# A change to a kernel

A Trainium2 kernel in Tile. Each change is traced through the code before it is run; then its result is given, and at the end why.

## The inputs

From the reference program:

~~~python
D_MODEL = 1024
BATCH = 1
SEQ = 1024
DEPTH = 2
N_MIXERS = 2
CHUNK = 64
NORM_EPS = 1e-6
L2_EPS = 1e-6
GLA_HEADS = 4
GLA_KEY = D_MODEL // 2
GLA_VAL = D_MODEL
GLA_DK = GLA_KEY // GLA_HEADS
GLA_DV = GLA_VAL // GLA_HEADS
GLA_RANK = 16
GLA_TAU = 16.0
GLA_IN = 2 * GLA_KEY + 2 * GLA_VAL + GLA_RANK
GDN_HEAD_DIM = 128
GDN_QK_HEADS = D_MODEL // GDN_HEAD_DIM
GDN_V_HEADS = 2 * GDN_QK_HEADS
GDN_KEY = GDN_QK_HEADS * GDN_HEAD_DIM
GDN_VAL = GDN_V_HEADS * GDN_HEAD_DIM
GDN_CONV = 4
GDN_CONV_CH = 2 * GDN_KEY + GDN_VAL
GDN_IN = GDN_CONV_CH + GDN_VAL + 2 * GDN_V_HEADS
D_FF = -(-8 * D_MODEL // (3 * 256)) * 256
kernel_name = 'gla_gated_deltanet_interleaved_hybrid'
_drawn_inputs = setup_inputs
def setup_inputs(seed: int = 0) -> dict:
    key = jax.random.key(seed)
    ks = jax.random.split(key, 20)
    f32 = jnp.float32
    n_gla = (DEPTH + 1) // 2
    n_gdn = DEPTH // 2
    def dense(k, shape, fan_in):
        return jax.random.normal(k, shape, f32) * fan_in ** -0.5
    def gain(k, shape):
        return 1.0 + 0.01 * jax.random.normal(k, shape, f32)
    x = jax.random.normal(ks[0], (BATCH, SEQ, D_MODEL), f32)
    gla_w_in = dense(ks[1], (n_gla, D_MODEL, GLA_IN), D_MODEL)
    gla_w_gate_up = dense(ks[2], (n_gla, GLA_RANK, GLA_KEY), GLA_RANK)
    gla_b_gate = 0.1 * jax.random.normal(ks[3], (n_gla, GLA_KEY), f32)
    gla_norm_w = gain(ks[4], (n_gla, GLA_DV))
    gla_w_out = dense(ks[5], (n_gla, GLA_VAL, D_MODEL), GLA_VAL)
    gdn_w_in = dense(ks[6], (n_gdn, D_MODEL, GDN_IN), D_MODEL)
    gdn_conv_w = dense(ks[7], (n_gdn, GDN_CONV, GDN_CONV_CH), GDN_CONV)
    gdn_a_log = jnp.log(jax.random.uniform(ks[8], (n_gdn, GDN_V_HEADS), f32, 1.0, 16.0))
    dt = jnp.exp(jax.random.uniform(ks[9], (n_gdn, GDN_V_HEADS), f32,
                                    math.log(1e-3), math.log(1e-1)))
    gdn_dt_bias = dt + jnp.log(-jnp.expm1(-dt))
    gdn_norm_w = gain(ks[10], (n_gdn, GDN_HEAD_DIM))
    gdn_w_out = dense(ks[11], (n_gdn, GDN_VAL, D_MODEL), GDN_VAL)
    mix_norm_w = gain(ks[12], (DEPTH, D_MODEL))
    ffn_norm_w = gain(ks[13], (DEPTH, D_MODEL))
    ffn_w_gate_up = dense(ks[14], (DEPTH, D_MODEL, 2 * D_FF), D_MODEL)
    ffn_w_down = dense(ks[15], (DEPTH, D_FF, D_MODEL), D_FF)
    final_norm_w = gain(ks[16], (D_MODEL,))
    return {
        'x': x,
        'gla_w_in': gla_w_in, 'gla_w_gate_up': gla_w_gate_up, 'gla_b_gate': gla_b_gate,
        'gla_norm_w': gla_norm_w, 'gla_w_out': gla_w_out,
        'gdn_w_in': gdn_w_in, 'gdn_conv_w': gdn_conv_w, 'gdn_a_log': gdn_a_log,
        'gdn_dt_bias': gdn_dt_bias, 'gdn_norm_w': gdn_norm_w, 'gdn_w_out': gdn_w_out,
        'mix_norm_w': mix_norm_w, 'ffn_norm_w': ffn_norm_w,
        'ffn_w_gate_up': ffn_w_gate_up, 'ffn_w_down': ffn_w_down,
        'final_norm_w': final_norm_w,
    }
def setup_inputs(seed=0):
    import zlib
    import numpy as np
    out = dict(_drawn_inputs(seed))
    spreads = {}
    factors = {'gla_norm_w': 26.989,
     'gdn_norm_w': 63.866,
     'mix_norm_w': 3.57,
     'ffn_norm_w': 19.03,
     'final_norm_w': 32.664}
    for name, (base, spread) in spreads.items():
        noise = np.random.default_rng([zlib.crc32(name.encode()), seed]).standard_normal(out[name].shape)
        drawn = base * np.exp(spread * noise) if base else spread * noise
        out[name] = __import__('jax').numpy.asarray(drawn.astype(out[name].dtype))
    for name, factor in factors.items():
        out[name] = (out[name] * factor).astype(out[name].dtype)
    return out
~~~

## The kernel

This version passes the check below. Parts that the changes do not touch are left out, as marked.

~~~python
from contextlib import ExitStack
import numpy as np
import concourse.bass as bass
import concourse.tile as tile
from concourse import bass_utils, mybir
F32 = mybir.dt.float32
F32R = mybir.dt.float32r
I32 = mybir.dt.int32
AF = mybir.ActivationFunctionType
ALU = mybir.AluOpType
PSUM = bass.MemoryType.PSUM
AX = mybir.AxisListType
P = 128
D = 1024
T = 1024
HT = 512
KT = 8
DFF = 2816
EPS = 1e-6
C = 4
# ... lines 21 to 26 stand in the diff
    for h in LEVELS[1:]:
        same = (i[:, None] // (2 * h)) == (i[None, :] // (2 * h))
        parts.append(same & (i[:, None] % (2 * h) < h) & (i[None, :] % (2 * h) >= h))
    reset = np.ones((P, HT))
    reset[:, ::P] = 0
    parts.append(reset)
# ... lines 33 to 41 stand in the diff
        self.dr = ctx.enter_context(tc.tile_pool(name="spill", bufs=1, space=bass.MemoryType.DRAM))
        self.pd = ctx.enter_context(tc.tile_pool(name="pd", bufs=3, space=PSUM))
        self.pp = ctx.enter_context(tc.tile_pool(name="pp", bufs=2, space=PSUM))
        self.pq = ctx.enter_context(tc.tile_pool(name="pq", bufs=3, space=PSUM))
        self.openh(a["x"][0])
        cst = self.cp.tile([P, 2 * P], F32, name="cst")
        nc.sync.dma_start(cst, a["const"][:, 0:2 * P])
        self.ident, self.upper = cst[:, 0:P], cst[:, P:2 * P]
        self.ones = self.cp.tile([P, P], F32, name="ones")
        nc.vector.memset(self.ones, 1.0)
        mix = self.columns("mix", [(a["mix_norm_w"].rearrange("l (k c) -> (l k) c", c=P), 16)])
        self.mixw = [mix[:, 8 * l:8 * l + 8] for l in range(2)]
    def openh(self, src):
        self.hs = self.tc.tile_pool(name="res", bufs=1, side="right", reuse_waits="tile")
# ... lines 56 to 61 left out
    def weightpools(self, es):
        self.wr, self.ws, self.tp = (self.pool(es, *x) for x in (("wraw", 2), ("wsplit", 2), ("units", 2)))
    def mixer(self, stage, l, src, w_out):
        with ExitStack() as es:
            self.xp = self.pool(es, "xmix", 1)
# ... lines 67 to 77 stand in the diff
        nc = self.nc
        n = sum(r for _, r in srcs)
        col = self.cp.tile([P, n], F32, name=f"col_{name}")
        rows = self.cp.tile([P, P], F32, name="rows", tag="rows")
        at = 0
        for src, r in srcs:
            nc.sync.dma_start(rows[at:at + r, :], src)
            at += r
        ps = self.prepps()
# ... lines 87 to 89 left out
    def loadrest(self):
        nc, a = self.nc, self.a
        flat = lambda t: t.rearrange("l (k c) -> (l k) c", c=P)
# ... lines 93 to 95 left out
        self.ffnw = [col[:, 7 + 8 * l:15 + 8 * l] for l in range(2)]
        self.conv = self.columns("conv", [(a["gdn_conv_w"][0].rearrange("s (k c) -> (s k) c", c=P), P)])
        g = self.cp.tile([P, P], F32, name="gtrows", tag="rows")
# ... lines 99 to 104 stand in the diff
        hi = self.ws.tile(shape, F32R, name="whi", tag="whi")
        lo = self.ws.tile(shape, F32R, name="wlo", tag="wlo")
        for sl, src in srcs:
            nc.sync.dma_start(raw[:, :, sl], src)
# ... lines 109 to 111 left out
    def loadcols(self, w, cols):
        v = w.rearrange("(k p) c -> p k c", p=P)
        at, srcs = 0, []
        for s, n in cols:
            srcs.append((slice(at, at + n), v[:, :, s:s + n]))
            at += n
        return self.loadw(srcs, [P, KT, at])
    def lowproj(self, w, c0, n, xs):
        nc = self.nc
        raw = self.wr.tile([P, KT, n], F32, name="raw", tag="raw")
        w2 = self.ws.tile([P, KT, 2 * n], F32R, name="w2", tag="whi")
        nc.sync.dma_start(raw, w.rearrange("(k p) c -> p k c", p=P)[:, :, c0:c0 + n])
        hi = w2[:, :, 0:n]
        nc.scalar.copy(hi, raw)
        nc.gpsimd.tensor_tensor(out=w2[:, :, n:2 * n], in0=raw, in1=hi.bitcast(F32), op=ALU.subtract)
        pss = []
        for x in xs:
            ps = self.dps()
            for k in range(KT):
                for i in ((1, 0) if k else (0, 1)):
                    nc.tensor.matmul(ps[0:n if i else 2 * n, :], hi[:, k, :] if i else w2[:, k, :], x[i][:, k, :],
# ... lines 133 to 140 stand in the diff
    def chan(self, ps, w, c0, x, ks=range(KT)):
        for k in ks:
            self.mm3(ps, [t[:, k, c0:c0 + P] for t in w], [t[:, k, :] for t in x], k == 0, k == ks[-1],
# ... lines 144 to 148 left out
    def rsqrt(self, s, n):
        nc = self.nc
        i = self.sm.tile([P, n], F32, name="rs_i", tag=f"rs_i{n}")
        y = self.sm.tile([P, n], F32, name="rs_y", tag=f"rs_y{n}")
        t = self.sm.tile([P, n], F32, name="rs_t", tag=f"rs_t{n}")
        nc.vector.tensor_scalar(out=i.bitcast(I32), in0=s.bitcast(I32), scalar1=1, scalar2=None,
# ... lines 155 to 164 stand in the diff
        self.nc.vector.tensor_scalar(out=s, in0=ss, scalar1=1.0 / dim, scalar2=EPS, op0=ALU.mult, op1=ALU.add)
        return self.rsqrt(s, n)
    def split(self, hi, lo, ps, w):
        nc = self.nc
        nc.scalar.activation(hi, ps, AF.Copy, scale=w)
        nc.vector.scalar_tensor_tensor(out=lo, in0=ps, scalar=w, in1=hi.bitcast(F32), op0=ALU.mult,
                                       op1=ALU.subtract)
    def normx(self, half, w, pool, scratch, tag="jk"):
# ... lines 173 to 175 left out
        r = self.normr(half, lambda i: scratch.tile([P, HT], F32, name="jk", tag=tag, bufs=2))
        for k in range(KT):
            xn = scratch.tile([P, C, P], F32, name="xn", tag=tag, bufs=2)
            src = self.hh[half][:, :, k * P:(k + 1) * P]
# ... lines 180 to 186 left out
    def normr(self, half, junktile):
        nc = self.nc
        ss = self.sm.tile([P, 2, C], F32, name="nss", tag="nss")
        for t in range(C):
            for i in range(2):
                junk = junktile(i)
                src = self.hh[half][:, t, i * HT:(i + 1) * HT]
# ... lines 194 to 201 left out
    def project(self, w, c0, xs):
        w = self.loadcols(w, [(c0, P)])
        for half, x in enumerate(xs):
            ps = self.dps()
# ... lines 206 to 212 stand in the diff
        return [self.dr.tile([P, T], F32, name=f"act{f}", tag=f"act{f}", bufs=2) for f in range(n)]
    def dps(self):
        return self.pd.tile([P, 512], F32, name="pd", tag="pd")
    def prepps(self):
        return self.pp.tile([P, 512], F32, name="pp", tag="pp")
    def seqps(self):
        return self.pq.tile([P, 512], F32, name="pq", tag="pq")
    def gla(self, es):
        nc, a = self.nc, self.a
        w_in = a["gla_w_in"][0]
        V, S, G, TE = nc.vector, nc.scalar, nc.gpsimd, nc.tensor
        act = self.acts(8)
        if True:
# ... lines 226 to 265 left out
            def late(hd, U):
                for half in range(2):
                    U[half]["r"] = self.tp.tile([P, 2, HT], F32, name="r", tag="sz", bufs=3)
                for i in range(2):
                    for half, ps in self.project(w_in, 2048 + hd * 256 + i * P, xs):
                        S.activation(U[half]["r"][:, i, :], ps, AF.Silu)
# ... lines 272 to 295 left out
                eg = mx.tile([P, HT], F32, name="eg", tag="eg", bufs=2)
# ... lines 297 to 303 left out
                kt = mx.tile([P, HT], F32, name="kt", tag="kt", bufs=2)
                S.copy(kt, ps)
                st = mx.tile([P, C, P], F32, name="st", tag="st", bufs=2)
# ... lines 307 to 358 left out
                    sq = mx.tile([P, 256], F32, name="sq", tag="sq")
# ... lines 360 to 369 left out
            U = [[{}, {}] for _ in range(4)]
# ... lines 371 to 391 left out
    def gdn(self, es):
        nc, a = self.nc, self.a
        w_in = a["gdn_w_in"][0]
        V, S, G, TE = nc.vector, nc.scalar, nc.gpsimd, nc.tensor
        NQ, B = 8, 32
        act = self.acts(16)
        if True:
            with ExitStack() as en:
# ... lines 400 to 407 stand in the diff
            nbx = cp.tile([P, B, B], F32, name="nbx")
            xix = cp.tile([P, 2, 8, B], F32, name="xix")
            tmpx = cp.tile([P, 80], F32, name="tmpx")
            two = cp.tile([2 * B, B], F32, name="two")
# ... lines 412 to 414 left out
            dtb = cp.tile([P, 16], F32, name="dtb")
            G.dma_start(ea, a["gdn_a_log"].to_broadcast([P, 16]))
            G.dma_start(dtb, a["gdn_dt_bias"].to_broadcast([P, 16]))
            S.activation(ea, ea, AF.Exp)
# ... lines 419 to 431 stand in the diff
                beta = tl("beta")
                S.activation(beta, ba[:, :, 0:16], AF.Exp, scale=-1.0)
                V.tensor_scalar(out=beta, in0=beta, scalar1=1.0, scalar2=None, op0=ALU.add)
                V.reciprocal(beta, beta)
# ... lines 436 to 448 left out
                V.scalar_tensor_tensor(out=p, in0=xa, scalar=0.0, in1=p, op0=ALU.max, op1=ALU.add)
                V.tensor_tensor(out=g, in0=p, in1=bc(ea), op=ALU.mult)
                V.tensor_scalar(out=g, in0=g, scalar1=-1.0, scalar2=None, op0=ALU.mult)
                ghi, glo = tl("ghi", F32R), tl("glo", F32R)
# ... lines 453 to 461 stand in the diff
                S.activation(flat(eg), ps[:, 0:P], AF.Exp)
# ... lines 463 to 560 stand in the diff
                xi = xix[:, half].rearrange("p m i -> p (m i)")
# ... lines 562 to 592 stand in the diff
                    nc.sync.dma_start(d2[:, :, :, b, :].rearrange("b p m i -> (b p) m i"), xi[b * B:(b + 1) * B])
# ... lines 594 to 632 stand in the diff
                    first = half == 0 and c == 0
                    hd = 2 * hq
                    if first:
# ... lines 636 to 643 stand in the diff
                            V.scalar_tensor_tensor(out=t, in0=pk[:, h2 * P:(h2 + 1) * P],
                                                   scalar=gt["neg"][:, half * C + c, hd + h2:hd + h2 + 1],
                                                   in1=r["vt"][:, h2, c, :], op0=ALU.mult, op1=ALU.add)
                            rt.append(t)
                        for h2 in range(2):
                            t = mx.tile([P, P], F32, name="ts", tag=f"ts{h2}")
# ... lines 650 to 666 stand in the diff
                            for h2 in range(2):
                                ssl = slice(h2 * P, (h2 + 1) * P)
                                V.scalar_tensor_tensor(out=st[:, ssl], in0=st[:, ssl],
# ... lines 670 to 682 stand in the diff
                            V.scalar_tensor_tensor(out=o[:, c, h2, :], in0=pso, scalar=rqc, in1=ts[h2],
# ... lines 684 to 736 stand in the diff
        self.act = self.acts(NT)
        x = self.normx(0, self.ffnw[l], self.xp, self.tp, "vch")
        w = self.a["ffn_w_gate_up"][l]
        self.part = {}
        for f in range(HEAD):
            pss = []
            for b in range(2):
                ws = self.loadcols(w, [(b * DFF + f * P, P)])
# ... lines 745 to 757 left out
    def prod(self, ps, a, b, first=True):
        n = a[0].shape[1]
        for k in range(n):
            self.mm3(ps, [t[:, k, :] for t in a], [t[:, k, :] for t in b], first and k == 0, k == n - 1,
                     skip_group_check=not first)
# ... lines 763 to 772 left out
    def pool(self, es, name, bufs, **kw):
        return es.enter_context(self.tc.tile_pool(name=name, bufs=bufs, reuse_waits="tile", **kw))
    def operand(self, pool, src, eng, tag="o"):
        hi, lo = (pool.tile(src.shape, F32R, name=tag + n, tag=tag + n) for n in ("hi", "lo"))
        self.nc.scalar.copy(hi, src)
        eng.tensor_tensor(out=lo, in0=src, in1=hi.bitcast(F32), op=ALU.subtract)
        return hi, lo
    def guweights(self, pool, l, f):
        w = self.a["ffn_w_gate_up"][l].rearrange("(k p) c -> p k c", p=P)
        raws = []
        for kh in range(2):
            raw = pool.tile([P, 4, 2, P], F32, name="raw", tag=f"raw{kh}")
# ... lines 785 to 789 left out
    def inputsums(self, l, B):
        nc = self.nc
        V, S, G = nc.vector, nc.scalar, nc.gpsimd
# ... lines 793 to 802 left out
            r = self.normr(1, lambda i: tm.tile([P, HT], F32, name="jk", tag="xn"))
# ... lines 804 to 848 left out
    def gateups(self, l, B):
        nc = self.nc
        V, S, G = nc.vector, nc.scalar, nc.gpsimd
# ... lines 852 to 889 left out
                nc.sync.dma_start(self.act[f][:, 0:HT], p1)
    def outs(self, w, act):
# ... lines 892 to 905 stand in the diff
                    nc.sync.dma_start(x[:, i, :], act[i][:, th * HT:(th + 1) * HT])
                x = self.operand(oo, x, G, "ox")
                for ch in range(2):
# ... lines 909 to 913 left out
    def downs(self, w, act, most=3):
        nc = self.nc
        V, S, G = nc.vector, nc.scalar, nc.gpsimd
# ... lines 917 to 938 left out
                def operand(eng, tag, src):
                    hi, lo = (whole(oo, F32R, tag + x, tag + x) for x in ("hi", "lo"))
                    S.copy(hi, src)
                    eng.tensor_tensor(out=lo, in0=src, in1=hi.bitcast(F32), op=ALU.subtract)
                    return hi, lo
# ... lines 944 to 973 left out
    def final(self, out):
        nc = self.nc
        with self.tc.tile_pool(name="fin", bufs=3) as p, self.tc.tile_pool(name="finc", bufs=1) as c:
# ... lines 977 to 1041 left out
~~~

## The check

Each version is built for the chip and then run in the instruction-level simulator with its race detector on. The run must end, and the outputs must be finite and agree with the reference within bounds. A version can fail by a data race, a semaphore race, a deadlock, NaN or inf, wrong values, a read of memory that it has not written, or a refusal by the build. The simulator fills memory that was never written with NaN and refuses most reads of bytes that still belong to an earlier tile. Tile gives a tile its slot at its first write; tiles of one tag take their slots in the order in which the code first writes them, while other ready work may be reordered; a deadlock over slots is found when the kernel is built.

## Change 1, to the kernel above

~~~diff
--- before.py
+++ after.py
@@ -21,6 +21,7 @@
 LEVELS = (64, 32, 16, 8, 4, 2, 1)
 NT = DFF // P
 HEAD = 3
+MASKED = -65536.0
 def shape_constants():
     i = np.arange(P)
     parts = [np.eye(P), i[:, None] <= i[None, :], i[:, None] > i[None, :]]
@@ -33,9 +34,38 @@
     return np.ascontiguousarray(np.concatenate([p.astype(np.float32) for p in parts], axis=1))
 NMASK = len(LEVELS) - 1
 NCONST = (3 + NMASK) * P + HT
+class Event:
+    at = None
+class Order:
+    def __init__(self):
+        self.clock = 0.0
+    def set(self, e, after=0.0):
+        e.at = self.clock + after
+    def run(self, strands, dense):
+        live = [[g, 0.0] for g in strands]
+        fill = [dense, 0.0]
+        def go(x):
+            r = x[1].at if isinstance(x[1], Event) else x[1]
+            if r is None or r > self.clock:
+                return False
+            v = next(x[0], "end")
+            if v == "end":
+                x[0] = None
+            else:
+                x[1] = v if isinstance(v, Event) else self.clock + (v or 0.0)
+            return True
+        while live or fill[0]:
+            if any(go(x) for x in live):
+                live = [x for x in live if x[0]]
+            elif not (fill[0] and go(fill)):
+                at = [x[1].at if isinstance(x[1], Event) else x[1] for x in live + [fill] if x[0]]
+                at = [t for t in at if t is not None]
+                assert at, "strands wait for one another"
+                self.clock = max(self.clock, min(at)) + 0.01
 class Trunk:
     def __init__(self, ctx, tc, a):
         self.ctx, self.tc, self.nc, self.a = ctx, tc, tc.nc, a
+        self.order = Order()
         nc = tc.nc
         self.cp = ctx.enter_context(tc.tile_pool(name="const", bufs=1))
         self.sm = ctx.enter_context(tc.tile_pool(name="small", bufs=2))
@@ -67,11 +97,11 @@
             self.weightpools(es)
             act = stage(es)
         self.openh(src)
+        self.outs(w_out, act[:4])
         self.xs = self.tc.tile_pool(name="xhalf", bufs=1, reuse_waits="tile")
         self.xp = self.xs.__enter__()
         with ExitStack() as es:
             self.weightpools(es)
-            self.outs(w_out, act[:4])
             self.downs(w_out[4 * P:], act[4:], 2)
             self.ffnhead(l)
     def columns(self, name, srcs):
@@ -99,6 +129,8 @@
         nc.sync.dma_start(g, a["const"][:, 2 * P:3 * P])
         self.gt = self.cp.tile([P, P], F32R, name="gt")
         nc.vector.tensor_copy(self.gt, g)
+        self.cut = self.cp.tile([P, P], F32R, name="cut")
+        nc.vector.tensor_scalar(out=self.cut, in0=self.ident, scalar1=MASKED, scalar2=None, op0=ALU.mult)
     def loadw(self, srcs, shape):
         nc = self.nc
         raw = self.wr.tile(shape, F32, name="raw", tag="raw")
@@ -133,8 +165,16 @@
                                      start=k == 0 and i == 0, stop=k == KT - 1 and i == 0)
             pss.append(ps)
         return pss
+    def mm(self, out, lhsT, rhs, start=True, stop=True, **kw):
+        n = int(np.prod(out.shape[1:]))
+        self.order.clock += n * 0.00044 + 0.003 if lhsT.dtype == F32R else max(n * 0.00169, 0.05) + 0.008
+        self.nc.tensor.matmul(out, lhsT, rhs, start=start, stop=stop, **kw)
+    def turn(self, ps, src):
+        for c in range(C):
+            self.order.clock += 0.11
+            self.nc.tensor.transpose(ps[:, c * P:(c + 1) * P], src(c), self.ident)
     def mm3(self, ps, lhs, rhs, first, last, **kw):
-        mm = self.nc.tensor.matmul
+        mm = self.mm
         mm(ps, lhs[0], rhs[0], start=first, stop=False, **kw)
         mm(ps, lhs[0], rhs[1], start=False, stop=False, **kw)
         mm(ps, lhs[1], rhs[0], start=False, stop=last, **kw)
@@ -155,10 +195,15 @@
                                 op0=ALU.logical_shift_right)
         nc.vector.tensor_scalar(out=y.bitcast(I32), in0=i.bitcast(I32), scalar1=-1, scalar2=0x5f3759df,
                                 op0=ALU.mult, op1=ALU.add)
-        for _ in range(3):
-            nc.vector.tensor_tensor(out=t, in0=y, in1=y, op=ALU.mult)
-            nc.vector.scalar_tensor_tensor(out=t, in0=t, scalar=-0.5, in1=s, op0=ALU.mult, op1=ALU.mult)
-            nc.vector.scalar_tensor_tensor(out=y, in0=t, scalar=1.5, in1=y, op0=ALU.add, op1=ALU.mult)
+        V = nc.vector
+        r = 0.375 ** 0.5
+        V.tensor_tensor(out=t, in0=y, in1=y, op=ALU.mult)
+        V.scalar_tensor_tensor(out=t, in0=t, scalar=r, in1=s, op0=ALU.mult, op1=ALU.mult)
+        V.scalar_tensor_tensor(out=t, in0=t, scalar=-1.25 / r, in1=t, op0=ALU.add, op1=ALU.mult)
+        V.scalar_tensor_tensor(out=y, in0=t, scalar=1.875, in1=y, op0=ALU.add, op1=ALU.mult)
+        V.tensor_tensor(out=t, in0=y, in1=y, op=ALU.mult)
+        V.scalar_tensor_tensor(out=t, in0=t, scalar=-0.5, in1=s, op0=ALU.mult, op1=ALU.mult)
+        V.scalar_tensor_tensor(out=y, in0=t, scalar=1.5, in1=y, op0=ALU.add, op1=ALU.mult)
         return y
     def rstd(self, ss, n, dim):
         s = self.sm.tile([P, n], F32, name="rs_s", tag=f"rs_s{n}")
@@ -206,7 +251,7 @@
             self.chan(ps, w, 0, x)
             yield half, ps
     def gateout(self, pool, ps, w, sz, dst):
-        y = pool.tile([P, HT], F32, name="y", tag="y", bufs=2)
+        y = pool.tile([P, HT], F32, name="y", tag="y")
         self.nc.vector.scalar_tensor_tensor(out=y, in0=ps, scalar=w, in1=sz, op0=ALU.mult, op1=ALU.mult)
         self.nc.sync.dma_start(dst, y)
     def acts(self, n):
@@ -400,8 +445,8 @@
                 sc = self.pool(en, "normx", 1)
                 xs = [self.normx(half, self.mixw[1], self.xp, sc) for half in range(2)]
             self.closeh()
+            cp = self.pool(es, "gdnc", 1, side="right")
             mx = self.pool(es, "gdnm", 1, side="right")
-            cp = self.pool(es, "gdnc", 1, side="right")
             dr = es.enter_context(self.tc.tile_pool(name="gdnd", bufs=2, space=bass.MemoryType.DRAM))
             xt = cp.tile([P, 8, P], F32, name="xt")
             G.memset(xt, 0.0)
@@ -419,13 +464,15 @@
             def bc(t):
                 return t.unsqueeze(1).to_broadcast([P, KT, 16])
             def gates():
+                pls = self.lowproj(w_in, 6 * D, B, xs)
+                yield 2.0
                 ps = self.prepps()
-                for half, pl in enumerate(self.lowproj(w_in, 6 * D, B, xs)):
+                for half, pl in enumerate(pls):
                     low = mx.tile([2 * B, HT], F32, name="low", tag="raw", bufs=2)
                     S.copy(low, pl[0:2 * B, :])
                     for t in range(C):
                         n = half * C + t
-                        TE.matmul(ps[:, n * B:(n + 1) * B], low[:, t * P:(t + 1) * P], two, start=True, stop=True)
+                        self.mm(ps[:, n * B:(n + 1) * B], low[:, t * P:(t + 1) * P], two)
                 ba = ps[:, 0:KT * B].rearrange("p (c n) -> p c n", n=B)
                 tl = lambda nm, dt=F32: cp.tile([P, KT, 16], dt, name=nm, tag=nm)
                 tmp6 = mx.tile([P, 6, KT, 16], F32, name="tmp6", tag="t4")
@@ -453,9 +500,10 @@
                 V.tensor_copy(ghi, g)
                 V.tensor_tensor(out=glo, in0=g, in1=ghi.bitcast(F32), op=ALU.subtract)
                 flat = lambda t: t.rearrange("p c h -> p (c h)")
+                yield 10.0
                 ps = self.prepps()
-                TE.matmul(ps[:, 0:P], self.upper, flat(g), start=True, stop=True)
-                TE.matmul(ps[:, P:2 * P], self.ones, flat(g), start=True, stop=True)
+                self.mm(ps[:, 0:P], self.upper, flat(g))
+                self.mm(ps[:, P:2 * P], self.ones, flat(g))
                 eg, neg, egl, egd = tl("egk"), tl("neg"), tl("egl"), tl("egd")
                 S.copy(flat(egd), ps[:, 0:P])
                 V.tensor_tensor(out=flat(egd), in0=ps[:, P:2 * P], in1=flat(egd), op=ALU.subtract)
@@ -463,98 +511,177 @@
                 S.activation(flat(egl), ps[:, P:2 * P], AF.Exp)
                 S.activation(egd, egd, AF.Exp)
                 V.tensor_scalar(out=neg, in0=eg, scalar1=-1.0, scalar2=None, op0=ALU.mult)
-                return dict(beta=beta, ghi=ghi, glo=glo, eg=eg, neg=neg, egl=egl, egd=egd)
-            def conv(ct, nm, U):
+                gt.update(beta=beta, ghi=ghi, glo=glo, eg=eg, neg=neg, egl=egl, egd=egd)
+                O.set(gated, 4.0)
+            O = self.order
+            events = lambda: [Event() for _ in range(2 * NQ)]
+            gated, keyed, valued, scored, solved, joined, turned, passed, posted, gating = Event(), *(events() for _ in range(9))
+            gt = {}
+            U = [{} for _ in range(2 * NQ)]
+            def project(c0, free):
+                w = self.loadcols(w_in, [(c0, P)])
+                for half, x in enumerate(xs):
+                    if free[half]:
+                        yield free[half]
+                    ps = self.dps()
+                    for k in range(KT):
+                        self.mm3(ps, [t[:, k, :] for t in w], [t[:, k, :] for t in x], k == 0, k == KT - 1)
+                        yield
+                    yield half, ps
+            def feed(work, done):
+                for v in work:
+                    if isinstance(v, tuple):
+                        done(*v)
+                    else:
+                        yield v
+            def before(hq, ev, n):
+                return [ev[2 * (hq - n) + half] if hq >= n else None for half in range(2)]
+            def conv(ct, nm, hq, free, ev):
                 tap = lambda s: self.conv[:, s * 32 + ct:s * 32 + ct + 1]
-                last = None
-                for half, ps in self.project(w_in, ct * P, xs):
-                    U[half][nm] = out = self.tp.tile([P, HT], F32, name=nm, tag=nm[0], bufs=4)
+                raws = []
+                def done(half, ps):
+                    U[2 * hq + half][nm] = out = self.tp.tile([P, HT], F32, name=nm, tag=nm[0], bufs=4)
                     raw = mx.tile([P, HT + 3], F32, name="raw", tag="raw", bufs=2)
+                    raws.append(raw)
                     S.copy(raw[:, 3:], ps)
                     if half == 0:
                         G.memset(raw[:, 0:3], 0.0)
-                        last = raw
                     else:
-                        G.tensor_copy(raw[:, 0:3], last[:, HT:HT + 3])
+                        G.tensor_copy(raw[:, 0:3], raws[0][:, HT:HT + 3])
                     S.activation(out, ps, AF.Copy, scale=tap(3))
                     for s in range(3):
                         V.scalar_tensor_tensor(out=out, in0=raw[:, s:s + HT], scalar=tap(s), in1=out,
                                                op0=ALU.mult, op1=ALU.add)
                     S.activation(out, out, AF.Silu)
-            def late(hq, U):
-                for half in range(2):
-                    U[half]["z"] = self.tp.tile([P, 2, HT], F32, name="sz", tag="sz", bufs=3)
+                    if ev:
+                        O.set(ev[2 * hq + half], 9.0)
+                yield from feed(project(ct * P, free), done)
+            def late(hq):
+                def done(half, ps):
+                    u = U[2 * hq + half]
+                    if i == 0:
+                        u["z"] = self.tp.tile([P, 2, HT], F32, name="sz", tag="sz", bufs=2)
+                    S.activation(u["z"][:, i, :], ps, AF.Silu)
+                    if i:
+                        O.set(gating[2 * hq + half])
                 for i in range(2):
-                    for half, ps in self.project(w_in, 4 * D + hq * 256 + i * P, xs):
-                        S.activation(U[half]["z"][:, i, :], ps, AF.Silu)
+                    yield from feed(project(4 * D + hq * 256 + i * P, before(hq, posted, 1)), done)
+            def dense():
+                for hq in range(NQ):
+                    yield from conv(8 + hq, "k", hq, before(hq, passed, 2), None)
+                    if hq == 0:
+                        yield from gates()
+                    yield from conv(hq, "q", hq, before(hq, passed, 2), keyed)
+                    if hq:
+                        yield from late(hq - 1)
+                    yield from conv(16 + 2 * hq, "v0", hq, before(hq, turned, 1), None)
+                    yield from conv(17 + 2 * hq, "v1", hq, before(hq, turned, 1), valued)
+                yield from late(NQ - 1)
             def cview(t):
                 return t.rearrange("p (c i) -> p c i", c=C)
-            def prep(hq, half, u):
-                q, k = u["q"], u["k"]
-                r = u
-                hc = slice(half * C, (half + 1) * C)
-                sc = lambda nm, n: mx.tile([P, n, C], F32, name=nm, tag=nm, bufs=3)
-                pk, pq = self.prepps(), self.prepps()
-                for c in range(C):
-                    sl = slice(c * P, (c + 1) * P)
-                    TE.matmul(pk[:, sl], k[:, sl], k[:, sl], start=True, stop=True)
-                for c in range(C):
-                    sl = slice(c * P, (c + 1) * P)
-                    TE.transpose(pq[:, sl], q[:, sl], self.ident)
-                s8 = sc("s8", 2)
-                jk = mx.tile([P, 2, C, P // 2], F32, name="jk", tag="raw", bufs=2)
-                for c in range(C):
-                    sl = slice(c * P, (c + 1) * P)
-                    j0, j1 = (jk[:, i].rearrange("p c w -> p (c w)")[:, 0:P] for i in range(2))
-                    S.activation(j0, pq[:, sl], AF.Square, accum_out=s8[:, 0, c:c + 1])
-                    V.scalar_tensor_tensor(out=j1, in0=pk[:, sl], scalar=1.0, in1=self.ident, op0=ALU.mult,
-                                           op1=ALU.mult, accum_out=s8[:, 1, c:c + 1])
-                s8f = s8.rearrange("p a c -> p (a c)")
-                V.tensor_scalar(out=s8f, in0=s8f, scalar1=EPS, scalar2=None, op0=ALU.add)
-                rs = self.rsqrt(s8.rearrange("p a c -> p (a c)"), 2 * C)
-                rsq, rsk = rs[:, 0:C], rs[:, C:2 * C]
-                rq, sk = sc("rq", 1), sc("sk", 1)
-                V.tensor_scalar(out=rq[:, 0, :], in0=rsq, scalar1=P ** -0.5, scalar2=None, op0=ALU.mult)
-                V.tensor_tensor(out=sk[:, 0, :], in0=s8[:, 1, :], in1=rsk, op=ALU.mult)
-                hv = lambda t: t[:, hc, 2 * hq:2 * hq + 2].rearrange("p c h -> p h c")
-                b2, nb2, b2d, egq = sc("b2", 2), sc("nb2", 2), sc("b2d", 2), sc("egq", 2)
-                rb = lambda t: t.unsqueeze(1).to_broadcast([P, 2, C])
+            def norms(hq):
+                ps = self.prepps()
+                us = U[2 * hq:2 * hq + 2]
+                for half in range(2):
+                    for i, nm in enumerate("qk"):
+                        sq = mx.tile([P, C, P], F32, name="sq", tag="t2", bufs=2)
+                        S.activation(sq.rearrange("p c i -> p (c i)"), us[half][nm], AF.Square)
+                        yield 1.5
+                        for c in range(C):
+                            n = half * 8 + i * C + c
+                            self.mm(ps[:, n:n + 1], sq[:, c, :], self.ones[:, 0:1])
+                sc = lambda nm, *n: mx.tile([P, *n], F32, name=nm, tag=nm, bufs=2)
+                s8 = sc("s8", 2, 2, C)
+                flat = s8.rearrange("p a b c -> p (a b c)")
+                V.tensor_scalar(out=flat, in0=ps[:, 0:16], scalar1=EPS, scalar2=None, op0=ALU.add)
+                rs = self.rsqrt(flat, 16).rearrange("p (a b c) -> p a b c", a=2, b=2)
+                rsq, rsk = rs[:, :, 0, :], rs[:, :, 1, :]
+                rq, sk = sc("rq", 2, C), sc("sk", 2, C)
+                V.tensor_scalar(out=rq, in0=rsq, scalar1=P ** -0.5, scalar2=None, op0=ALU.mult)
+                V.tensor_tensor(out=sk, in0=s8[:, :, 1, :], in1=rsk, op=ALU.mult)
+                hv = lambda t: t[:, :, 2 * hq:2 * hq + 2].rearrange("p (a c) h -> p a h c", a=2)
+                rb = lambda t: t.unsqueeze(2).to_broadcast([P, 2, 2, C])
+                b2, nb2, b2d, egq = (sc(nm, 2, 2, C) for nm in ("b2", "nb2", "b2d", "egq"))
                 V.tensor_tensor(out=b2, in0=hv(gt["beta"]), in1=rb(rsk), op=ALU.mult)
                 V.tensor_tensor(out=b2, in0=b2, in1=rb(rsk), op=ALU.mult)
                 V.tensor_scalar(out=nb2, in0=b2, scalar1=-1.0, scalar2=None, op0=ALU.mult)
                 V.tensor_tensor(out=b2d, in0=b2, in1=hv(gt["egd"]), op=ALU.mult)
-                V.tensor_tensor(out=egq, in0=hv(gt["eg"]), in1=rb(rq[:, 0, :]), op=ALU.mult)
-                r.update(rq=rq, b2=b2, b2d=b2d, egq=egq)
+                V.tensor_tensor(out=egq, in0=hv(gt["eg"]), in1=rb(rq), op=ALU.mult)
+                for half, u in enumerate(us):
+                    u.update(rq=rq[:, half], sk=sk[:, half], b2=b2[:, half], nb2=nb2[:, half], b2d=b2d[:, half],
+                             egq=egq[:, half])
+            def prep(n):
+                hq, half = divmod(n, 2)
+                u = U[n]
+                hc = slice(half * C, (half + 1) * C)
+                if n == 0:
+                    yield gated
+                if half == 0:
+                    yield keyed[n]
+                    yield keyed[n + 1]
+                    yield from norms(hq)
+                    yield 4.0
+                if n >= 2:
+                    yield joined[n - 2]
+                q, k = u["q"], u["k"]
                 dec = mx.tile([P, 2, C, P], F32, name="dec", tag="t1")
                 up = self.upper.unsqueeze(1).to_broadcast([P, C, P])
                 for h2 in range(2):
-                    ps = self.prepps()
-                    for i, nm in enumerate(("ghi", "glo")):
+                    rhs = []
+                    for nm in ("ghi", "glo"):
                         gs = gt[nm].bitcast(F32)[:, hc, 2 * hq + h2:2 * hq + h2 + 1].to_broadcast([P, C, P])
                         rh = mx.tile([P, C, P], F32R, name="rh", tag="t2", bufs=2)
                         G.tensor_tensor(out=rh, in0=up, in1=gs, op=ALU.mult)
-                        TE.matmul(ps, self.gt, rh.rearrange("p c i -> p (c i)"), start=i == 0, stop=i == 1)
+                        rhs.append(rh)
+                    yield 3.0
+                    ps = self.prepps()
+                    psv = cview(ps)
+                    self.mm(psv, self.cut, self.gt.unsqueeze(1).to_broadcast([P, C, P]), True, False)
+                    self.mm(psv, self.gt, rhs[0], False, False)
+                    self.mm(psv, self.gt, rhs[1], False, True)
                     S.activation(dec[:, h2].rearrange("p c i -> p (c i)"), ps, AF.Exp)
-                    G.tensor_tensor(out=dec[:, h2], in0=dec[:, h2], in1=up, op=ALU.mult)
-                nt = mx.tile([P, 8, P], F32, name="nt", tag="nt")
-                at = mx.tile([P, 8, P], F32, name="at", tag="at", bufs=2)
+                yield 1.5
+                nt = mx.tile([P, 8, P], F32, name="nt", tag="nt", bufs=2)
+                pk = self.prepps()
+                for c in range(C):
+                    sl = slice(c * P, (c + 1) * P)
+                    self.mm(pk[:, sl], k[:, sl], k[:, sl])
                 for h2 in range(2):
                     for c in range(C):
                         V.scalar_tensor_tensor(out=nt[:, h2 * C + c, :], in0=pk[:, c * P:(c + 1) * P],
-                                               scalar=nb2[:, h2, c:c + 1], in1=dec[:, h2, c, :],
+                                               scalar=u["nb2"][:, h2, c:c + 1], in1=dec[:, h2, c, :],
                                                op0=ALU.mult, op1=ALU.mult)
+                O.set(scored[n], 4.0)
+                u["nt"] = nt
+                yield 2.0
+                if n >= 2:
+                    yield passed[n - 2]
+                u["at"] = at = mx.tile([P, 8, P], F32, name="at", tag="at", bufs=2)
+                ps = self.prepps()
+                for c in range(C):
+                    sl = slice(c * P, (c + 1) * P)
+                    self.mm(ps[:, sl], k[:, sl], q[:, sl])
+                for h2 in range(2):
+                    V.tensor_tensor(out=at[:, h2 * C:(h2 + 1) * C, :], in0=cview(ps), in1=dec[:, h2], op=ALU.mult)
+                yield 2.5
+                yield valued[n]
+                u["vt"] = vt = mx.tile([P, 2, C, P], F32, name="vt", tag="vt", bufs=2)
+                for h2 in range(2):
+                    ps = self.prepps()
+                    self.turn(ps, lambda c: u[f"v{h2}"][:, c * P:(c + 1) * P])
+                    V.tensor_tensor(out=vt[:, h2], in0=cview(ps), in1=u["sk"].unsqueeze(2).to_broadcast([P, C, P]),
+                                    op=ALU.mult)
+                O.set(turned[n], 2.0)
+            def solve(n):
+                half = n % 2
+                yield scored[n]
+                nt = U[n]["nt"]
                 d1 = dr.tile([4, 8, B, B], F32, name="d1", tag="d1")
                 for b in range(4):
                     sb = slice(b * B, (b + 1) * B)
                     nc.sync.dma_start(d1[b].rearrange("p j i -> j p i"), nt[sb, :, sb])
                 for b in range(4):
                     nc.sync.dma_start(nbx[b * B:(b + 1) * B], d1.rearrange("b p j i -> (b p) j i"))
-                ps = self.prepps()
-                for c in range(C):
-                    sl = slice(c * P, (c + 1) * P)
-                    TE.matmul(ps[:, sl], k[:, sl], q[:, sl], start=True, stop=True)
-                for h2 in range(2):
-                    V.tensor_tensor(out=at[:, h2 * C:(h2 + 1) * C, :], in0=cview(ps), in1=dec[:, h2], op=ALU.mult)
                 for b in range(4):
                     sb = slice(b * B, (b + 1) * B)
                     G.memset(nt[sb, :, sb], 0.0)
@@ -562,31 +689,17 @@
                 G.memset(xi, 0.0)
                 for b in range(4):
                     G.memset(xi[b * B:(b + 1) * B, b::B + 4], 1.0)
-                r.update(sk=sk, at=at, nt=nt)
-            def solve(hq, half, u):
-                r = u
-                k, sk = u["k"], r["sk"]
-                ps = self.prepps()
-                for c in range(C):
-                    sl = slice(c * P, (c + 1) * P)
-                    TE.transpose(ps[:, sl], k[:, sl], self.ident)
-                kt = mx.tile([P, HT], F32, name="kt", tag="kt")
-                S.copy(kt, ps)
-                vt = mx.tile([P, 2, C, P], F32, name="vt", tag="vt")
-                for h2 in range(2):
-                    ps = self.prepps()
-                    for c in range(C):
-                        sl = slice(c * P, (c + 1) * P)
-                        TE.transpose(ps[:, sl], u[f"v{h2}"][:, sl], self.ident)
-                    V.tensor_tensor(out=vt[:, h2], in0=cview(ps), in1=sk[:, 0, :].unsqueeze(2).to_broadcast([P, C, P]),
-                                    op=ALU.mult)
+                yield 6.0
                 xv = xix[:, half].rearrange("p m i -> p i m")
                 for s in range(B - 1):
-                    n, w = B - 1 - s, s // 4 + 1
-                    tv = tmpx[:, 0:n * w].rearrange("p (i m) -> p i m", m=w)
-                    V.tensor_tensor(out=tv, in0=nbx[:, s, s + 1:].unsqueeze(2).to_broadcast([P, n, w]),
-                                    in1=xv[:, s:s + 1, 0:w].to_broadcast([P, n, w]), op=ALU.mult)
+                    m, w = B - 1 - s, s // 4 + 1
+                    tv = tmpx[:, 0:m * w].rearrange("p (i m) -> p i m", m=w)
+                    V.tensor_tensor(out=tv, in0=nbx[:, s, s + 1:].unsqueeze(2).to_broadcast([P, m, w]),
+                                    in1=xv[:, s:s + 1, 0:w].to_broadcast([P, m, w]), op=ALU.mult)
                     V.tensor_tensor(out=xv[:, s + 1:, 0:w], in0=xv[:, s + 1:, 0:w], in1=tv, op=ALU.add)
+                    yield 0.75
+                if n:
+                    yield joined[n - 1]
                 d2 = dr.tile([4, 8, 8, 4, B], F32, name="d2", tag="d2")
                 xi = xix[:, half]
                 for b in range(4):
@@ -594,39 +707,52 @@
                 for b in range(4):
                     sb = slice(b * B, (b + 1) * B)
                     nc.sync.dma_start(xt[sb, :, sb], d2[b].rearrange("p m g i -> (m g) p i"))
-                r.update(kt=kt, vt=vt)
-            def join(r):
-                nt = r["nt"]
-                tt = mx.tile([P, 8, P], F32, name="tt", tag="tt")
+                O.set(solved[n], 8.0)
+            def join(n):
+                yield solved[n]
+                if n >= 2:
+                    yield passed[n - 2]
+                nt = U[n]["nt"]
+                tt = mx.tile([P, 8, P], F32, name="tt", tag="tt", bufs=2)
                 xd = mx.tile([P, 8, P], F32, name="xd", tag="t3")
                 V.transpose(xd.rearrange("p a b -> p (a b)"), xt.rearrange("p a b -> p (a b)"))
                 S.copy(tt, xt)
+                yield 2.5
                 rr = mx.tile([P, 8, P], F32, name="rr", tag="t4")
                 def quad(lhs, rhs, h2, kn=P, n=P):
                     ps = self.seqps()
                     for c in range(C):
-                        TE.matmul(ps[0:n, c * P + P - n:(c + 1) * P], lhs[0:kn, h2 * C + c, 0:n],
-                                  rhs[0:kn, h2 * C + c, P - n:P], start=True, stop=True)
+                        self.mm(ps[0:n, c * P + P - n:(c + 1) * P], lhs[0:kn, h2 * C + c, 0:n],
+                                rhs[0:kn, h2 * C + c, P - n:P])
                     return cview(ps)[0:n, :, P - n:P]
                 hs = [slice(h2 * C, (h2 + 1) * C) for h2 in range(2)]
                 up = lambda t, h2, n: t[0:n, hs[h2], P - n:P]
                 for h2 in range(2):
                     S.copy(rr[:, hs[h2], :], quad(nt, xd, h2))
+                    yield 0.5
+                yield 1.5
                 for h2 in range(2):
                     V.tensor_tensor(out=up(tt, h2, 96), in0=up(tt, h2, 96), in1=quad(rr, xt, h2, n=96), op=ALU.add)
+                    yield 0.5
+                yield 1.5
                 ya = mx.tile([96, 8, P], F32, name="ya", tag="t3")
                 for h2 in range(2):
                     S.copy(up(ya, h2, 96), quad(rr, tt, h2, n=96))
+                    yield 0.5
+                yield 1.2
                 for h2 in range(2):
                     V.tensor_tensor(out=up(tt, h2, 64), in0=up(tt, h2, 64), in1=quad(rr, ya, h2, kn=96, n=64), op=ALU.add)
-                r["tt"] = tt
-            def seq(hq, half, u):
-                r = u
+                U[n]["tt"] = tt
+                O.set(joined[n], 1.5)
+            def seq(n):
+                hq, half = divmod(n, 2)
+                r = u = U[n]
+                yield joined[n]
+                yield turned[n]
                 if half == 0:
                     self.state = mx.tile([P, 256], F32, name="gstate", tag="gstate", bufs=2)
                 st = self.state
                 q, k = u["q"], u["k"]
-                o = mx.tile([P, C, 2, P], F32, name="o", tag="o")
                 ss = mx.tile([P, C, 2], F32, name="oss", tag="oss", bufs=2)
                 for c in range(C):
                     sl = slice(c * P, (c + 1) * P)
@@ -636,8 +762,14 @@
                         rt = [r["vt"][:, h2, c, :] for h2 in range(2)]
                     else:
                         pk = self.seqps()
-                        TE.matmul(pk[:, 0:256], k[:, sl], st, start=True, stop=True)
-                        TE.matmul(pk[:, 256:512], q[:, sl], st, start=True, stop=True)
+                        self.mm(pk[:, 0:256], k[:, sl], st)
+                        self.mm(pk[:, 256:512], q[:, sl], st)
+                    if c == 0:
+                        ps = self.seqps()
+                        self.turn(ps, lambda c: k[:, c * P:(c + 1) * P])
+                        kt = mx.tile([P, HT], F32, name="kt", tag="kt")
+                        S.copy(kt, ps)
+                    if not first:
                         rt, ts = [], []
                         for h2 in range(2):
                             t = mx.tile([P, P], F32, name="rt", tag=f"rt{h2}")
@@ -650,17 +782,19 @@
                             S.activation(t, pk[:, 256 + h2 * P:256 + (h2 + 1) * P], AF.Copy,
                                          scale=r["egq"][:, h2, c:c + 1])
                             ts.append(t)
+                        yield 1.8
                     pw = self.seqps()
                     for h2 in range(2):
-                        TE.matmul(pw[:, h2 * P:(h2 + 1) * P], r["tt"][:, h2 * C + c, :], rt[h2], start=True, stop=True)
+                        self.mm(pw[:, h2 * P:(h2 + 1) * P], r["tt"][:, h2 * C + c, :], rt[h2])
                     un = mx.tile([P, 2, P], F32, name="un", tag="un")
                     ud = mx.tile([P, 2, P], F32, name="ud", tag="ud")
                     for h2 in range(2):
                         S.activation(ud[:, h2, :], pw[:, h2 * P:(h2 + 1) * P], AF.Copy, scale=r["b2d"][:, h2, c:c + 1])
                     for h2 in range(2):
                         S.activation(un[:, h2, :], pw[:, h2 * P:(h2 + 1) * P], AF.Copy, scale=r["b2"][:, h2, c:c + 1])
+                    yield 2.0
                     if not (half == 1 and c == C - 1):
-                        TE.matmul(pw[:, 256:512], r["kt"][:, sl], ud.rearrange("p a b -> p (a b)"), start=True, stop=True)
+                        self.mm(pw[:, 256:512], kt[:, sl], ud.rearrange("p a b -> p (a b)"))
                         if first:
                             V.tensor_copy(st, pw[:, 256:512])
                         else:
@@ -670,13 +804,16 @@
                                                        scalar=gt["egl"][:, half * C + c, hd + h2:hd + h2 + 1],
                                                        in1=pw[:, 256 + h2 * P:256 + (h2 + 1) * P],
                                                        op0=ALU.mult, op1=ALU.add)
+                    if c == 0:
+                        if n:
+                            yield posted[n - 1]
+                        o = mx.tile([P, C, 2, P], F32, name="o", tag="o")
                     po = self.seqps()
                     for h2 in range(2):
-                        TE.matmul(po[:, h2 * P:(h2 + 1) * P], r["at"][:, h2 * C + c, :], un[:, h2, :],
-                                  start=True, stop=True)
+                        self.mm(po[:, h2 * P:(h2 + 1) * P], r["at"][:, h2 * C + c, :], un[:, h2, :])
                     for h2 in range(2):
                         pso = po[:, h2 * P:(h2 + 1) * P]
-                        rqc = r["rq"][:, 0, c:c + 1]
+                        rqc = r["rq"][:, c:c + 1]
                         if first:
                             V.tensor_scalar(out=o[:, c, h2, :], in0=pso, scalar1=rqc, scalar2=None, op0=ALU.mult)
                         else:
@@ -684,53 +821,32 @@
                                                    op0=ALU.mult, op1=ALU.add)
                         sq = mx.tile([P, P], F32, name="osq", tag=f"ts{h2}")
                         S.activation(sq, o[:, c, h2, :], AF.Square, accum_out=ss[:, c, h2:h2 + 1])
+                    if c < C - 1:
+                        yield 1.8
                 u["o"] = o, ss
-            def post(hq, half, u):
+                O.set(passed[n], 1.0)
+            def post(n):
+                hq, half = divmod(n, 2)
+                u = U[n]
+                yield passed[n]
                 o, ss = u["o"]
                 rs = self.rstd(ss.rearrange("p c h -> p (c h)"), 2 * C, P)
                 for h2 in range(2):
-                    ps = self.seqps()
                     V.tensor_tensor(out=o[:, :, h2, :], in0=o[:, :, h2, :], op=ALU.mult,
                                     in1=rs[:, h2:2 * C:2].unsqueeze(2).to_broadcast([P, C, P]))
-                    for c in range(C):
-                        TE.transpose(ps[:, c * P:(c + 1) * P], o[:, c, h2, :], self.ident)
+                yield 5.0
+                yield gating[n]
+                for h2 in range(2):
+                    ps = self.seqps()
+                    self.turn(ps, lambda c: o[:, c, h2, :])
                     self.gateout(mx, ps, self.gdnw, u["z"][:, h2, :],
                                  act[2 * hq + h2][:, half * HT:(half + 1) * HT])
-            U = [[{}, {}] for _ in range(NQ)]
-            k_ = lambda hq: hq < NQ and conv(8 + hq, "k", U[hq])
-            q_ = lambda hq: hq < NQ and conv(hq, "q", U[hq])
-            def v_(hq):
-                if hq < NQ:
-                    conv(16 + 2 * hq, "v0", U[hq])
-                    conv(17 + 2 * hq, "v1", U[hq])
-            run = lambda f, hq, half: hq < NQ and f(hq, half, U[hq][half])
-            k_(0)
-            gt = gates()
-            q_(0)
-            prep(0, 0, U[0][0])
-            v_(0)
-            solve(0, 0, U[0][0])
-            join(U[0][0])
-            prep(0, 1, U[0][1])
-            k_(1)
-            late(0, U[0])
-            for hq in range(NQ):
-                solve(hq, 1, U[hq][1])
-                seq(hq, 0, U[hq][0])
-                q_(hq + 1)
-                run(prep, hq + 1, 0)
-                v_(hq + 1)
-                post(hq, 0, U[hq][0])
-                join(U[hq][1])
-                run(solve, hq + 1, 0)
-                seq(hq, 1, U[hq][1])
-                if hq + 1 < NQ:
-                    late(hq + 1, U[hq + 1])
-                k_(hq + 2)
-                run(prep, hq + 1, 1)
-                post(hq, 1, U[hq][1])
-                if hq + 1 < NQ:
-                    join(U[hq + 1][0])
+                O.set(posted[n])
+            def each(f):
+                for n in range(2 * NQ):
+                    yield from f(n)
+            with self.tc.manual_schedule(engines={mybir.EngineType.PE}):
+                O.run([each(seq), each(post), each(join), each(prep), each(solve)], dense())
         return act
     def ffnhead(self, l):
         nc = self.nc
@@ -892,14 +1008,14 @@
         nc = self.nc
         V, S, G = nc.vector, nc.scalar, nc.gpsimd
         with ExitStack() as es:
-            ar, oo = self.pool(es, "oraw", 1), self.pool(es, "oops", 2)
+            ar, oo = self.pool(es, "oraw", 1), self.pool(es, "oops", 1)
             wv = w.rearrange("(k p) c -> p k c", p=P)
             raws = []
             for ch in range(2):
                 r = ar.tile([P, 4, HT], F32, name="rw", tag=f"rw{ch}")
                 nc.sync.dma_start(r, wv[:, 0:4, ch * HT:(ch + 1) * HT])
                 raws.append(r)
-            ws = [self.operand(oo, r, G, "ow") for r in raws]
+            ws = [self.operand(oo, r, G, f"ow{ch}") for ch, r in enumerate(raws)]
             for th in range(2):
                 x = ar.tile([P, 4, HT], F32, name="rx", tag="rx")
                 for i in range(4):
~~~

### Trace

1. Hunks in order.
- `MASKED`, `Event`, `Order`: a trace-time clock that interleaves generators.
- `mixer`: `outs` moves ahead of the `xhalf` pool and `weightpools`.
- `self.cut` = ident × −65536, F32R.
- `mm`, `turn`: wrappers.
- `rsqrt`: three Newton steps become one third-order step plus one Newton step.
- `gateout`: `y` drops to one slot.
- `cp` and `mx` swap opening order.
- `gates` becomes a generator, with both `lowproj` tiles taken first.
- `conv`, `late`, `dense`: gated by events; `sz` goes from 3 slots to 2.
- `norms`: new; tag `t2`, one-column matmuls, both halves at once.
- `prep`: mask added by matmul; `nt`, `vt` (and `tt` in `join`) get 2 slots.
- `solve`, `join`, `seq`, `post`: generators; `kt` moves to `seq`.
- `manual_schedule` on PE.
- `outs`: `oops` has 1 slot, tags `ow0`, `ow1`.

2. `rsqrt`. With a = s·y², t = r·a, and (t − 1.25/r)·t = 0.375a² − 1.25a. Adding 1.875 gives the third-order inverse-root step, which equals 1 at a = 1. Does the seed hold? The ALU is fp32, so the seed loses about 2^-24 of 1.6e9, some 100 units in the last place. An error of 3.5% falls to about 2.5·(0.035)³ ≈ 1e-4, then to 1.5·(1e-4)² ≈ 2e-8. Accuracy is kept.

3. Mask. `mm(psv, self.cut, gt broadcast, True, False)` gives out[m,n] = −65536·gt[m,n], with gt = (m > n). `up[m,n]` is (m ≤ n), so the mask falls exactly where the removed multiply zeroed. The decay sum over k with k > m and k ≤ n is empty for m > n, so the argument is −65536 and Exp gives 0. Kept entries start at 0 and lose no precision. The first matmul has start=True and covers all 512 columns of the bank; the next two accumulate. `cut` is written in `loadrest` beside `gt`, as F32R by VectorE, and −65536 is exact. The moving operand has a zero-step middle dimension; whether F32R accepts it, the Trainium skill does not say.

4. `norms`. Matmul n = half·8 + i·4 + c writes column n, matching `s8` as (half, q/k, c). `sq[:, c, :]` is [channel, token], so the output holds per-token sums on partitions, as the old diagonal did. Each has start=True: the Trainium skill ("PSUM — Partial Sum Buffer") states that this clears bits and not data, so columns 0 to 15 survive. `hv` yields [P, half, h, c], `rb` broadcasts over h, and `b2[:, half]` is [P, 2, C] as before. `u["sk"]` and `rq[:, c:c+1]` are [P, C] and [P, 1]. The operands are plain F32; a one-column output is new.

5. Slots of `norms` tiles, 2 each. `norms(hq)` overwrites those of hq−2, read by `seq(2hq−4)` and `seq(2hq−3)`. It follows `keyed[2hq+1]`, set after the q projection that yields `passed[2hq−3]`. Those readers are already traced. `rs_y16`: `post` uses n = 8 tags, and `rs` is consumed without a yield.

6. `prepps`, 2 slots. Is a bank held over a yield while others allocate? `norms` holds `ps` across `yield 1.5`. Other users are `gates` (finished before `gated`) and `prep` itself, the same strand. `solve` no longer takes one. In `prep` every `ps` has its readers traced before the next yield. `gates` takes 2 of 3 `dps` slots inside the dense strand, alone.

7. `seqps`, 3 slots. `seq` holds `pw` over `yield 2.0`, then writes `pw[:, 256:512]`. If the other two slots were also held by tiles whose release needs a later PE instruction, the next allocation would close a cycle under fixed PE order. `pk` has its readers traced before `yield 1.8`, so only `pw` is held.
- `join` allocates one tile per quad, at spacings 0.5, then 2.0, 0.5, 2.0, 0.5, 1.7, and 0 for the last pair, which has no yield between.
- `join(m)` overlaps `seq(m−1)`. Tightest run: ya h0 at T, ya h1 at T+0.5+, last pair at T+2.2+. From ya h1 onward there are three allocations within 1.7 plus matmul time.
- Matmul time: each quad advances the clock 4·(96·0.00169+0.008) = 0.68, and the yield delay counts from after it. ya h1 starts at T1, ends at T1+0.68, and the pair starts no earlier than T1+0.68+0.5+1.2 = T1+2.38. `seq` resumes 2.0 after a point before T1, and `seq` is first in `live`. So it resumes before the pair. Closed for `join` alone: at most two.
- `post(m−2)` adds two at once. It runs 6.0 after `passed[m−2]`, or later on `gating`. `join(m)` also starts on `passed[m−2]`, with quads from about 3.5 after it. `seq(m−1)` starts at once if `joined[m−1]` and `turned[m−1]` are set.

8. Can `post` and a `join` quad both land in one `pw` gap? At c == 0, `seq(n)` yields 1.8, then 2.0, finishes `pw`, then waits on `posted[n−1]`. `post(n−1)` fires at passed+5 or later, with passed set 1.0 after `seq(n−1)` ends at E. `seq(n)` starting at E: pk 0.88, turn 0.44, 1.8, pw 0.45 gives E+3.6, resume E+5.6. `post` fires at E+6.0 or later, after that resume. If `seq(n)` starts late on `joined[n]`, then `join(n+1)` needs `solved[n+1]`, set 8.0 after `solve(n+1)` passes `joined[n]`, so its first quad comes 10.5 after `joined[n]`. The c == 0 gap ends near 5.6 after it, plus dense fill of at most 0.7 a step. Only `post`'s two can fall inside; two fit. For c ≥ 1 `post(n−1)` is done and `post(n)` not begun. Likely no third allocation appears.

9. Single-buffer tiles. `xt`: `solve(n)` writes it after `joined[n−1]`, set once all readers in `join(n−1)` are traced. `nt`, 2 slots: `prep(n)` waits `joined[n−2]`. `nbx`, `tmpx`, `xix` stay in one strand. `at`, `tt` wait `passed[n−2]`; `vt` is allocated after that same wait. `o` waits `posted[n−1]`. `kt` is per `seq`. `t4` for `tmp6` is finished before `gated`. `xd` then `ya` on `t3` keeps the old order.

10. Projection tags. `k`, `q`: 4 slots, wait `passed` of hq−2. `v`: four tiles per head, and each waits `turned` of its half. `sz`: allocation order is half 0, half 1, each after `posted` of hq−1. Event cycle? `late(hq−1)` waits `posted[2hq−4..]`, which needs `gating` from `late(hq−2)`, already issued. `v0(hq)` needs `turned[2hq−1]`, needing `passed[2hq−3]` and `valued`, both upstream. Weights are loaded before waits, but only the dense strand uses them. No cycle.

11. `outs`. Two `ow` tags at one slot keep both weights live; `ox` readers precede the next `th`. Lines 909 to 913 are left out, so any use of closed pools there is unseen. SBUF in `gdn`: +4 KiB each for `nt`, `vt`, `tt`, −4 for `sz` (bufs 2), −2 for `y`, +0.5 for `cut`, plus `kt` unchanged: about +6.5 KiB. The total cannot be formed.

12. Weighing. No printed line yields a fault. The riskiest access is the second write to `pw` under fixed PE order. Remaining risks are SBUF space, the broadcast F32R operand and timing margins. The forecast is a pass.

Verdict before the run: it passes the check (chance of passing: 62 in 100).

### Result

The version passed the check. It also gave the right result on a Trainium2 chip.

## Why change 1 passed

A near version read memory that it had not written, or went out of bounds:

~~~text
RuntimeError: Attempt to read data for sbuf tensor sz_14498 (id: 1946) accessed memory that's potentially conflicting with
  - sz_13144 (line 561, 
~~~

From that version to this one (the hunks that bear on the fault; 8 others are left out):

~~~diff
--- before.py
+++ after.py
@@ -516,5 +516,5 @@
             O = self.order
             events = lambda: [Event() for _ in range(2 * NQ)]
-            gated, keyed, valued, scored, solved, joined, turned, passed, posted = Event(), *(events() for _ in range(8))
+            gated, keyed, valued, scored, solved, joined, turned, passed, posted, gating = Event(), *(events() for _ in range(9))
             gt = {}
             U = [{} for _ in range(2 * NQ)]
@@ -558,9 +558,13 @@
                 yield from feed(project(ct * P, free), done)
             def late(hq):
-                for half in range(2):
-                    U[2 * hq + half]["z"] = self.tp.tile([P, 2, HT], F32, name="sz", tag="sz", bufs=2)
+                def done(half, ps):
+                    u = U[2 * hq + half]
+                    if i == 0:
+                        u["z"] = self.tp.tile([P, 2, HT], F32, name="sz", tag="sz", bufs=2)
+                    S.activation(u["z"][:, i, :], ps, AF.Silu)
+                    if i:
+                        O.set(gating[2 * hq + half])
                 for i in range(2):
-                    yield from feed(project(4 * D + hq * 256 + i * P, before(hq, posted, 1)),
-                                    lambda half, ps: S.activation(U[2 * hq + half]["z"][:, i, :], ps, AF.Silu))
+                    yield from feed(project(4 * D + hq * 256 + i * P, before(hq, posted, 1)), done)
             def dense():
                 for hq in range(NQ):
@@ -825,4 +836,5 @@
                                     in1=rs[:, h2:2 * C:2].unsqueeze(2).to_broadcast([P, C, P]))
                 yield 5.0
+                yield gating[n]
                 for h2 in range(2):
                     ps = self.seqps()
~~~

The easiest place to break is the trace order of writer and reader for tiles passed between strands, above all `u["z"]` on tag `sz`, cut from 3 slots to 2. The rule comes from the code and the message: dependencies follow the order in which instructions are traced, so a read traced before its write is not held back and finds the slot's earlier tile.

In the near version `late` bound `["z"]` to both tiles at its start, and only then waited on `posted`. `post` had no wait for those writes. `dense` issues `late(hq - 1)` only after the q projection of the next head, so `gateout` could be traced on a `z` whose `S.activation(..., AF.Silu)` was not yet traced. That fits the message: a read of `sz_14498` meeting bytes of `sz_13144`. The message does not name the reader, but the only printed read of `u["z"]` is `in1=sz` in `gateout`, and line 561 of the near version is the `tile` call for `sz` in `late`.

The passing version adds `yield gating[n]` ahead of `gateout`, and `if i: O.set(gating[2 * hq + half])` fires only after both writes `z[:, 0, :]` and `z[:, 1, :]`. In the other direction, `before(hq, posted, 1)` holds the new tile's first write until the old tile's readers are traced; the near version had that wait too, and it does not protect the read. In the earlier kernel the fixed call order put `late` before `post`.

The trace in hindsight. Step 10 came nearest: it tied `sz` to `posted` and `gating`, but tested `gating` only for an event cycle, never as the guard of the read; step 12 ranked `pw` riskiest instead.

Step 11 holds: "+4 KiB each for `nt`, `vt`, `tt`, −4 … −2 … +0.5 … about +6.5 KiB" leaves out `oops`, which lies outside `gdn`, so the sum 12 − 4 − 2 + 0.5 = 6.5 stands. Step 8 is false for even n: `yield 1.8` stands under `if not first:`, so with `half == 0` and `c == 0` there is no `pk` and no such yield, and `seq` resumes earlier than E+5.6. In step 7 the 0.68 holds only for the 96-column quads; the 128-column quads advance the clock by 0.90 and the 64-column quads by 0.46. The 6.0 and 3.5 in step 7 count from the end of `seq`; from the time of `passed` they are 5.0 and 2.5.

Step 11 rested on left-out lines for `outs`; steps 7 and 8 rested on clock estimates. The build, the simulator run and the chip run settle SBUF space, the broadcast F32R operand, the one-column matmuls and the `seqps` margin.

To carry over. When straight-line stages become interleaved generators, check each tile handed between strands for two waits: one that traces the read after the tile's last write, and one that traces the slot's next first write after the old readers.
